# A change to a kernel

A Trainium2 kernel in raw Bass. Each change is traced through the code before it is run; then its result is given, and at the end why.

## The inputs

From the reference program:

~~~python
D_MODEL = 1024
BATCH = 1
SEQ = 128
DEPTH = 1
DEC_BATCH = 1
DEC_SEQ = 512
PAST_LEN = 128
F32 = jnp.float32
GRID_W = 64
EPS = 1e-6
FNET_W = 256
FNET_GROUPS = 4
LRU_W = 256
LRU_BLOCKS = 4
LRU_CONV = 4
LRU_C = 8.0
SC_W = 256
SC_CONV = 3
MLA_HEADS = 8
Q_LORA = 384
KV_LORA = 256
NOPE = 64
ROPE = 32
V_DIM = 64
QK_DIM = NOPE + ROPE
MLA_OUT = MLA_HEADS * V_DIM
N_FREQ = ROPE // 4
ROPE_BASE = 10000.0
ATTN_SCALE = QK_DIM ** -0.5
Q_BLOCK = 128
N_BRANCH = 4
IN_WIDTHS = (FNET_W, LRU_W, LRU_W, SC_W, SC_W, SC_W, Q_LORA, KV_LORA, ROPE)
D_IN = FNET_W + 2 * LRU_W + 3 * SC_W + Q_LORA + KV_LORA + ROPE
N_GROUPS = 4
EXP_PER_GROUP = 8
N_EXPERTS = N_GROUPS * EXP_PER_GROUP
TOP_K = 2
D_EXPERT = 256
kernel_name = 'hybrid_diffusion_prefix_trunk_step'
~~~

The reference program's inputs, by name, type and shape:

~~~text
x_prompt: float32 [1, 128, 1024]
x_sample: float32 [1, 512, 1024]
cache_ckv: float32 [1, 1, 128, 256]
cache_krope: float32 [1, 1, 128, 32]
state_rglru: float32 [1, 1, 2, 256]
c: float32 [1, 1024]
c_ctx: float32 [1024]
norm1_g: float32 [1, 1024]
norm2_g: float32 [1, 1024]
w_ada: float32 [1, 1024, 6144]
b_ada: float32 [1, 6144]
w_in: float32 [1, 1024, 2208]
lru_conv: float32 [1, 4, 256]
lru_wa: float32 [1, 2, 4, 64, 64]
lru_ba: float32 [1, 2, 256]
lru_wx: float32 [1, 2, 4, 64, 64]
lru_bx: float32 [1, 2, 256]
lru_lam: float32 [1, 2, 256]
sc_conv: float32 [1, 3, 256]
g_qa: float32 [1, 384]
w_qb: float32 [1, 384, 8, 96]
g_kva: float32 [1, 256]
w_kvb: float32 [1, 256, 8, 128]
g_qn: float32 [1, 96]
g_kn: float32 [1, 96]
w_pf: float32 [1, 256, 1024]
w_pl: float32 [1, 256, 1024]
w_ps: float32 [1, 256, 1024]
w_pm: float32 [1, 512, 1024]
w_gate: float32 [1, 1024, 4096]
w_out: float32 [1, 1024, 1024]
w_gr: float32 [1, 1024, 4]
b_gr: float32 [1, 4]
w_er: float32 [1, 1024, 32]
b_er: float32 [1, 32]
w1: float32 [1, 32, 1024, 256]
w3: float32 [1, 32, 1024, 256]
w2: float32 [1, 32, 256, 1024]
~~~

## The kernel

This version passes the check below. Parts that the changes do not touch are left out, as marked.

~~~python
from contextlib import ExitStack
import numpy as np
import concourse.bass as bass
from concourse import mybir
P = 128
D = 1024
KD = D // P
NLAT = 512
NCTX = 128
NT = NLAT + NCTX
TT = NT // P
LT = NLAT // P
# ... lines 13 to 16 left out
NOPE, ROPE, VD = 64, 32, 64
QK = NOPE + ROPE
HALF = ROPE // 2
# ... lines 20 to 24 left out
EPS = 1e-6
ADA = 6 * D // P
ADA_CHUNKS = 12
NG, NE8, NE = 4, 8, 32
FE = 256
C = 64
PAIRS = NE // 2
XCH = (2 * NT - 1) // C
XBLOCK = 4
NX = P
MAIN = NE * C
XCOLS = (XCH + 1) // 2
TCOLS = PAIRS + XCOLS
LOGITS = NG + NE
# ... lines 39 to 48 left out
RING = 4096
EW = KD * 2 * FE + 2 * D
# ... lines 51 to 64 left out
CONST, NCONST = columns([("ident", P), ("tri", P), ("cos", LT * HALF), ("sin", LT * HALF), ("rev4", NG),
                         ("rev8", NE8), ("ebase", NE), ("xio", NX), ("tok", TT), ("cs64", 2 * P),
                         ("dftc", 2 * P)])
ROWS, NROWS = columns([("gk", ROPE), ("gq", ROPE), ("br", LOGITS)])
TINY, NTINY = columns([("ss1", TT), ("ss2", 2 * TT), ("ssq", 2 * TT), ("sskr", KT), ("rs", 16), ("mhalf", 10),
# ... lines 70 to 73 left out
FRONT = [(n, 1) for n in ("ar0", "ar2", "ada_a0", "xt0", "xt1", "xt2", "xt3", "ar1", "ar3", "xt4", "xt5", "ada_a1",
                          "xt6", "xt7",
                          "xl0", "xl1", "ar4", "c0", "c1", "ar5", "xs0", "l00r", "l00i", "xs1", "ar6",
                          "gl0", "l01r", "l01i", "gl1", "ar7", "b0", "l10r", "l10i", "b1", "ar8", "uf0", "ar9",
                          "l11r", "l11i", "uf1", "ar10", "fa0", "fa1", "fa2", "fa3", "fa4", "ar11", "fy0", "fy1",
# ... lines 79 to 86 stand in the diff
def drained_count(n):
    return sum(d for i, (_, d) in enumerate(FRONT[:n + 1]) if i % 4 == n % 4)
LAST_IN_SLOT = [drained_count(max(i for i in range(len(FRONT)) if i % 4 == s)) for s in range(4)]
# ... lines 90 to 93 left out
USE = {n: (slot, i) for slot, names in enumerate(RING_USES) for i, n in enumerate(names)}
LAST_JOB = {"win0": "c1", "win1": "gl1", "win2": "uf1", "dft": "fy1", "qkvA": "qkv4", "qkvB": "qkv4", "wq": "q4"}
UNITS = [(2 * p + j, t) for p in range(H // 2) for t in range(TT) for j in range(2)]
# ... lines 97 to 109 stand in the diff
HK, HT = KD // 2, NT // 2
GATE_UNITS = KD // 2 * 4
def build(nc, a, out):
    ctx = ExitStack()
    with ctx:
        def sb(name, n, dt=F32):
            return ctx.enter_context(nc.sbuf_tensor(name, [P, n], dt))
        def sem(name):
            return ctx.enter_context(nc.semaphore(name))
        def view(t, at, *shape):
# ... lines 120 to 123 left out
            return v.rearrange(f"p ({' '.join(names)}) -> p {' '.join(names)}",
                               **{x: s for x, s in zip(names[1:], shape[1:])})
        psum = ctx.enter_context(nc.psum_tensor("psum", [P, 4, 1024], F32))
# ... lines 127 to 130 left out
        x1 = view(r_h, 0, TT, D)
# ... lines 132 to 139 left out
        y_sb = view(r_bv, EW, 2, D)
# ... lines 141 to 158 left out
        gate_e = view(r_t, 2 * FE, 2, FE)
# ... lines 160 to 200 left out
        h2 = [h2_homes[t % H2_EARLY] for t in range(TT)]
        wexp = [[x[:, 0:W13], x[:, W13:EW]] for x in (r_a, r_c, r_w, r_ys, r_bv)]
# ... lines 203 to 207 left out
        xgT = [view(r_ckv, 0, KD, P), view(r_lru, 0, KD, P)]
# ... lines 209 to 221 left out
        shift_diag = view(r_sc, 2, 2, LOGITS)[0:LOGITS]
# ... lines 223 to 227 left out
        ones = sb("ones", P)
        adasum = view(sb("adasum", 16), 0, 8, 2)
        tab = view(sb("tab", TCOLS * 3, I32), 0, TCOLS, 3)
        xinfo = sb("xinfo", XCH + XBLOCK, I32)
# ... lines 232 to 256 left out
        def tiny(name, i=0, n=None):
            lo, hi = TINY[name]
            return tinys[:, lo + i:(lo + i + n) if n else hi]
# ... lines 260 to 275 left out
        h2_d = nc.dram_tensor("h2_scratch", [NT, D], F32, kind="Internal").ap()
        table_d = nc.dram_tensor("table_scratch", [2 * (TCOLS - PAIRS) + XBLOCK, C, 3], I32, kind="Internal").ap()
        loaded = {n: sem("loaded_" + n) for n in ("cond", "cols", "x0", "x1", "consts", "rows", "lruw", "cache", "wr", "wkv",
# ... lines 279 to 281 left out
        filled = sem("front_filled")
# ... lines 283 to 335 left out
        s_wo = sem("wout_filled")
        s_x1 = sem("x1_ready")
        s_sq2 = sem("x1_squares")
        s_var = sem("variance_ready")
        s_r2 = sem("rstd2_ready")
        s_h2 = sem("h2_ready")
        s_h2d = [sem("h2_early_stored"), sem("h2_late_stored")]
# ... lines 343 to 346 left out
        s_wb = sem("shift_diagonal_ready")
# ... lines 348 to 351 left out
        s_cum = sem("counts_ready")
        s_pre = sem("prefix_filled")
        s_cnt = sem("totals_filled")
        s_cntd = sem("totals_taken")
        s_slot = sem("slots_ready")
# ... lines 357 to 361 left out
        s_xtab = sem("overflow_table_ready")
        s_over = sem("overflow_stored")
        w13_loaded = [sem(f"w13_loaded{i}") for i in range(NBUF)]
        w2_loaded = [sem(f"w2_loaded{i}") for i in range(NBUF)]
        s_x1d = sem("x1_stored")
        s_gl = sem("slot_g2_begun")
        s_g2 = sem("slot_g2_ready")
        xg_loaded = [sem(f"xg_loaded{i}") for i in range(2)]
        s_xT = sem("xgT_filled")
        s_xTd = sem("xgT_ready")
        s_A = sem("hidden_filled")
        s_eth = sem("expert_tanh")
        s_e1 = sem("expert_gated")
        s_hid = sem("hidden_ready")
        s_hf = sem("hiddenT_filled")
# ... lines 377 to 383 stand in the diff
                                          sem("x_gated"), sem("x_hidden_ready"))
        x_hf, x_hT = sem("x_hiddenT_filled"), sem("x_hiddenT_ready")
        x_pause, x_go = sem("x_paused"), sem("x_chunk_may_start")
        x_g2 = sem("x_slot_g2")
        x_Y, x_yd, x_st = sem("x_yfilled"), sem("x_ytaken"), sem("x_stored")
        act_step, dve_step, pool_step = sem("act_step"), sem("dve_step"), sem("pool_step")
# ... lines 390 to 396 left out
        def take(eng, name):
            eng.wait_ge(filled, filled_count(name))
# ... lines 399 to 411 left out
        def ring_wait(eng, name):
            slot, i = USE[name]
            eng.wait_ge(ring_loaded[slot], 16 * (i + 1))
# ... lines 415 to 427 left out
        def _(sp):
            def load(name, dst, src):
                sp.dma_start(dst, src).then_inc(loaded[name], 16)
            def ring_free(name):
                slot, i = USE[name]
                if i:
                    before = RING_USES[slot][i - 1]
                    sp.wait_ge(filled, filled_count(LAST_JOB.get(before, before.replace("ada", "ar"))))
            def ring(name, src):
                ring_free(name)
                slot, _ = USE[name]
                sp.dma_start(wring[slot][:, 0:src.shape[1]], src).then_inc(ring_loaded[slot], 16)
# ... lines 440 to 452 left out
            sp.wait_ge(filled, filled_count(f"xt{KD - 1}"))
# ... lines 454 to 471 left out
            def gate_unit(u):
                i, b = divmod(u, 4)
                lo, hi = BRANCH[b]
                slot = r_w[:, u % 2 * RING:u % 2 * RING + 3 * D]
                for j in range(2):
                    sp.dma_start(slot[:, j * D:(j + 1) * D], a["w_gate"][2 * i + j, :, b * D:(b + 1) * D]) \
                        .then_inc(unit_loaded[u % 2], 16)
                    sp.dma_start(slot[:, 2 * D + j * (hi - lo) * P:2 * D + (j + 1) * (hi - lo) * P],
                                 a["w_br"][2 * i + j, :, lo * P:hi * P]).then_inc(unit_loaded[u % 2], 16)
# ... lines 481 to 491 left out
            def load_w13(i):
                u, e = STREAM[i]
                w = (a["w_e"][bass.ds(e_x, 1), :, 0:W13].rearrange("a p n -> (a p) n") if e is None
                     else a["w_e"][e, :, 0:W13])
                sp.dma_start(wexp[i % NBUF][0], w).then_inc(w13_loaded[i % NBUF], 16)
            def load_w2(i, parts=None):
                u, e = STREAM[i]
                homes = wexp[i % NBUF][1:]
                width = 2 * D // len(homes)
                for n in range(len(homes)) if parts is None else parts:
                    cut = slice(W13 + n * width, W13 + (n + 1) * width)
                    w = (a["w_e"][bass.ds(e_x, 1), :, cut].rearrange("a p n -> (a p) n") if e is None
                         else a["w_e"][e, :, cut])
                    sp.dma_start(homes[n], w).then_inc(w2_loaded[i % NBUF], 16)
            for e in range(2):
                load_w13(e)
                load_w2(e)
# ... lines 509 to 515 left out
            sp.wait_ge(s_mdone, GATE_UNITS)
            sp.wait_ge(s_rowsd, 16)
# ... lines 518 to 533 stand in the diff
            sp.wait_ge(s_x1d, 16 * TT)
# ... lines 535 to 549 stand in the diff
                    load_w13(i)
                if u and AFTER[u - 1]:
                    sp.wait_ge(s_Y, u)
                    for i in AFTER[u - 1]:
                        load_w2(i)
            def load_chunk(x):
                sp.wait_ge(x_go, x)
                sp.wait_ge(s_over, 32)
                e = sp.value_load(xinfo[0:1, bass.ds(x, 1)], min_val=0, max_val=NE - 1)
                sp.dma_start(xtab[0:C, :], table_d[bass.ds(x, 1), :, :].rearrange("a p k -> (a p) k")) \
                    .then_inc(x_idx, 16)
# ... lines 561 to 567 stand in the diff
        def _(pe):
            mm, flip = nc.tensor.matmul, nc.tensor.transpose
            def begin(name):
                n = JOB[name]
                if n >= 4:
                    pe.wait_ge(drained[n % 4], drained_count(n - 4))
                return psum[:, n % 4, :]
            def both(o, w, x, **flags):
                mm(o[:, 0:NLAT], w, x[:, 0:NLAT], **flags)
                return mm(o[:, NLAT:NT], w, x[:, NLAT:NT], **flags)
            def modulation(ch):
                w = ring_wait(pe, f"ada{ch}").rearrange("p (k n) -> p k n", k=KD)
                o = begin(f"ar{ch}")
                for kk in range(2):
                    for j in range(4):
                        ins = mm(o[32 * j:32 * (j + 1), 0:512], scond32[:, 2 * j + kk, :], w[:, 2 * j + kk, :],
                                 start=(kk == 0), stop=(kk == 1))
                ins.then_inc(filled, 1)
            def modulation_T(name, chunks):
                o = begin(name)
# ... lines 588 to 592 left out
                ins.then_inc(filled, 1)
            def tokens_T(k):
# ... lines 595 to 597 left out
                ins.then_inc(filled, 1)
# ... lines 599 to 613 left out
            def wide_z(name):
# ... lines 615 to 619 left out
                ins.then_inc(filled, 1)
            def lru_gates(d, j):
                for x in range(2):
# ... lines 623 to 625 left out
                    both(o, lruw[:, (d * 2 + x) * 2 + j, :], xc[:, j, :], start=True, stop=True).then_inc(filled, 1)
# ... lines 627 to 651 left out
            for t in range(TT):
# ... lines 653 to 656 left out
                ins.then_inc(filled, 1)
# ... lines 658 to 660 left out
            wc = const("dftc").rearrange("p (s n) -> p s n", s=2)
            for j in range(2):
# ... lines 663 to 670 left out
                ins.then_inc(filled, 1)
            def qkv(t):
# ... lines 673 to 678 left out
                ins.then_inc(filled, 1)
            def latents_T(t):
# ... lines 681 to 684 left out
                ins.then_inc(filled, 1)
# ... lines 686 to 692 left out
            def keys_values(t):
# ... lines 694 to 704 left out
                ins.then_inc(filled, 1)
            def queries(t):
                o = begin(f"q{t}")
                w = ring_wait(pe, "wq")[:, 0:3 * H * QK].rearrange("p (k n) -> p k n", k=3)
                for k in range(3):
                    x = qcT[:, k, t * P:(t + 1) * P]
                    mm(o[:, 0:512], x, w[:, k, 0:512], start=(k == 0), stop=(k == 2))
                    ins = mm(o[:, 512:H * QK], x, w[:, k, 512:H * QK], start=(k == 0), stop=(k == 2))
                ins.then_inc(filled, 1)
            def heads_T(name, n):
                o = begin(name)
# ... lines 716 to 718 left out
                ins.then_inc(filled, 1)
            keys_values(0)
            latents_T(TT - 1)
            for t in range(1, KT):
                keys_values(t)
                heads_T(f"kt{t - 1}", t - 1)
                if t == 4:
                    o = begin("rt")
                    pe.wait_ge(s_mod1, 3)
                    flip(o[0:8 * KD, 0:P], rowsrc.rearrange("p i k -> p (i k)"), ident).then_inc(filled, 1)
                    o = begin("wb")
                    pe.wait_ge(loaded["wr"], 16)
# ... lines 731 to 745 stand in the diff
            def scores(i):
                h, t = UNITS[i]
# ... lines 748 to 750 left out
                if t < LT:
                    mm(o[:, 0:NLAT], q, kT[0:QK, h, 0:NLAT], start=True, stop=True)
                    ins = mm(o[:, NLAT:NT], q, kT[0:QK, h, NT:KEYS], start=True, stop=True)
                else:
                    ins = mm(o[:, 0:NCTX], q, kT[0:QK, h, NLAT:NT], start=True, stop=True)
# ... lines 756 to 810 left out
            for u in range(GATE_UNITS):
                lo, hi = BRANCH[u % 4]
# ... lines 813 to 815 left out
                wb = view(r_w, at + 2 * D, 2, hi - lo, P)
# ... lines 817 to 849 left out
            def output(t, n, ks):
                for k in ks:
                    w = ring_wait(pe, "woutA" if k < 4 else "woutB")
                    ins = mm(out_bank(t, n), merged[:, k, t * P:(t + 1) * P],
                             w[:, (k % 4) * D + n * 512:(k % 4) * D + (n + 1) * 512], start=(k == 0), stop=(k == KD - 1))
                if k == KD - 1:
                    ins.then_inc(s_wo, 1)
            def x1_T(t, h):
                pe.wait_ge(s_x1, 2 * t + h + 1)
                if t:
                    pe.wait_ge(s_htd, 2 * t + h - 1)
                for k in range(KD // 2):
                    at = h * 512 + k * P
                    ins = flip(psum[:, 3, at:at + P], x1[:, t, at:at + P], ident)
                ins.then_inc(s_ht, 1)
            def logits(t, h):
                pe.wait_ge(s_htd, 2 * t + h + 1)
                pe.wait_ge(s_wr, 1 if t < LT else 2)
                if t >= 2:
                    pe.wait_ge(s_lgd, t - 1)
                for k in range(KD // 2):
                    ins = mm(psum[:, 2, t % 2 * 512:t % 2 * 512 + LOGITS], xT[h][:, k, :], w_rm[t // LT][h][:, k, :],
                             start=(h == 0 and k == 0), stop=(h == 1 and k == KD // 2 - 1))
                ins.then_inc(s_lg, 1)
            def counts_ahead(t):
                pe.wait_ge(s_cum, t + 1)
                mm(psum[:, 1, t * NE:(t + 1) * NE], ones[:, :], part("cum", t), start=True, stop=False)
            def prefix(t):
                pe.wait_ge(s_onehot, t + 1)
                mm(psum[:, 1, t * NE:(t + 1) * NE], tri, part("msum", t), start=False, stop=True).then_inc(s_pre, 1)
            def table(t):
                pe.wait_ge(s_sel, t + 1)
                for i in range(2):
                    ins = mm(psum[:, 1, 512:512 + 3 * PAIRS], part_hot[t][:, i, :],
                             col_hot[:, i, t].rearrange("p c k -> p (c k)"), start=(t == 0 and i == 0),
                             stop=(t == TT - 1 and i == 1))
                return ins
            pe.wait_ge(s_mdone, GATE_UNITS)
            for t in range(2):
                for n in range(2):
# ... lines 890 to 954 stand in the diff
            mm(psum[:, 1, TT * NE:(TT + 1) * NE], ones[:, :], part("cum", TT), start=True, stop=True).then_inc(s_cnt, 1)
            def rows_T(x):
# ... lines 957 to 964 stand in the diff
                return ins
            def hidden_T(slot, x):
                for f in range(2):
                    ins = flip(psum[:, slot, 512 + f * P:512 + (f + 1) * P], x[:, f * P:(f + 1) * P], ident)
                return ins
            def project(halves):
                for n in range(2):
                    for f in range(2):
                        for lo, homes, hid in halves:
                            w = homes[f] if len(homes) == 2 else homes[0][:, f * D:(f + 1) * D]
                            ins = mm(psum[lo:lo + C, 2, n * 512:(n + 1) * 512], hid[:, f, :],
                                     w[:, n * 512:(n + 1) * 512], start=(f == 0), stop=(f == 1))
                return ins
            def pair_T(p):
                pe.wait_ge(xg_loaded[p % 2], 16 * (p // 2 + 1))
                rows_T(xg[:, p % 2, :]).then_inc(s_xT, 1)
            def hidden_of(u):
# ... lines 982 to 989 stand in the diff
            pair_T(1)
            pe.wait_ge(s_xsel, 1)
            for j in range(2 * TT):
                ins = mm(psum[:, 2, 512:512 + 3 * XCOLS], x_part_hot[:, j, :],
                         r3("xcol", 3 * XCOLS)[:, j, :], start=(j == 0), stop=(j == 2 * TT - 1))
            ins.then_inc(s_xtabf, 1)
            for u in range(LAST + 1):
                if u < LAST:
                    hidden_of(u + 1)
# ... lines 999 to 1006 stand in the diff
                if u:
                    pe.wait_ge(s_yd, u)
                pe.wait_ge(s_hT, u + 1)
                project([(lo, wexp[i % NBUF][1:], hT[:, u % 2, :, lo:lo + C]) for lo, i in zip((0, C), AT[u])]) \
                    .then_inc(s_Y, 1)
                if u != LAST - 1:
                    continue
                pe.wait_ge(s_yd, LAST)
                pe.wait_ge(s_slot, 1)
                n_x = pe.value_load(xinfo[0:1, XCH:XCH + 1], min_val=1, max_val=XCH)
                def chunk(x):
# ... lines 1018 to 1021 left out
                    hidden(3, [(0, x_wexp, x_xgT)]).then_inc(x_A, 1)
                    pe.wait_ge(x_h, x)
                    hidden_T(3, x_gate).then_inc(x_hf, 1)
# ... lines 1025 to 1027 left out
                overflow(pe, n_x, chunk)
        @block.scalar
        def _(act):
# ... lines 1031 to 1037 left out
            for t in range(TT):
                if t == 3:
                    act.wait_ge(loaded["x1"], 16)
# ... lines 1041 to 1204 left out
            def squares(t, h):
                act.wait_ge(s_x1, 2 * t + h + 1)
                if t or h:
                    act.wait_ge(s_sq2, 2 * t + h)
                A(view(r_y, 2 * D + 512, 512), x1[:, t, h * 512:(h + 1) * 512], ACT.Square, scale=D ** -0.5,
                  accum_out=tiny("ss2", 2 * t + h, 1)).then_inc(s_sq2, 1)
            def take_x1T(t, h):
                act.wait_ge(s_ht, 2 * t + h + 1)
                if t:
                    act.wait_ge(s_lg, 2 * t + h - 1)
                A(xT[h], psum[:, 3, h * 512:(h + 1) * 512].rearrange("p (k n) -> p k n", k=KD // 2), ACT.Copy) \
                    .then_inc(s_htd, 1)
            def router_exps(t):
                act.wait_ge(s_rexp, 2 * t + 1)
                A(r("e4"), r("e4"), ACT.Exp, accum_out=top(2)).then_inc(s_ract, 1)
# ... lines 1220 to 1248 stand in the diff
                act.wait_ge(s_xT, p + 1)
                A(xgT[p % 2], psum[:, 0, :].rearrange("p (k n) -> p k n", k=KD), ACT.Copy).then_inc(s_xTd, 1)
            def hidden_act(u):
                act.wait_ge(s_A, u + 1)
                A(gate_e[:, u % 2, :], psum[:, H_SLOT[u % 2], 0:FE], ACT.Tanh, scale=0.5).then_inc(s_eth, 1)
# ... lines 1254 to 1256 left out
            act.wait_ge(s_xtab, 2)
            hidden_act(0)
            for p in range(LAST + 1):
                if p < LAST:
                    hidden_act(p + 1)
                if p + 2 <= LAST:
# ... lines 1263 to 1265 left out
                for n in range(2):
                    A(slot_g2[n], g2_row[:, 0, n * 512:(n + 1) * 512], ACT.Copy,
                      scale=pair_w[:, TAB_COL[p], 0:1]).then_inc(s_gl, 1)
                if p != LAST - 1:
                    continue
                act.wait_ge(s_slot, 1)
                n_x = act.value_load(xinfo[0:1, XCH:XCH + 1], min_val=1, max_val=XCH)
                def chunk(x):
# ... lines 1274 to 1277 left out
                    A(x_gate[0:C, :], psum[0:C, 3, 0:FE], ACT.Tanh, scale=0.5).then_inc(x_th, 1)
# ... lines 1279 to 1282 left out
        def _(dve):
# ... lines 1284 to 1286 left out
            v.memset(ones[:, :], 1.0).then_inc(s_set, 1)
# ... lines 1288 to 1461 left out
            v.tensor_scalar(tiny("sskr"), tiny("sskr"), EPS, None, ALU.add).then_inc(s_ksq, 1)
# ... lines 1463 to 1470 left out
            def take_rows():
                o = take(dve, "rt")
                v.tensor_copy(rowsT[0:8 * KD, :], o[0:8 * KD, 0:P]).then_inc(drain("rt"), 1)
                wait_drained(dve, "rt")
                dve.sem_inc(s_rowsT, 1)
                o = take(dve, "wb")
                v.tensor_copy(shift_col, o[0:LOGITS, 0:2]).then_inc(drain("wb"), 1)
                wait_drained(dve, "wb")
                v.tensor_scalar(shift_diag[:, 0, :], ident[0:LOGITS, 0:LOGITS], shift_col[:, 0:1], None, ALU.mult)
                v.tensor_scalar(shift_diag[:, 1, :], ident[0:LOGITS, 0:LOGITS], shift_col[:, 1:2], None, ALU.mult) \
                    .then_inc(s_wb, 1)
            def take_shift():
                o = take(dve, "wc")
                dve.wait_ge(loaded["rows"], 16)
                v.tensor_tensor(shift_row, o[:, 0:2 * LOGITS].rearrange("p (i n) -> p i n", i=2),
                                spread(row("br"), 1, 2), ALU.add).then_inc(drain("wc"), 1)
            def keys_dve(t):
                o, b = take(dve, f"vk{t}"), t % 2
                if t >= 2:
                    dve.wait_ge(filled, filled_count(f"kt{t - 2}"))
# ... lines 1491 to 1507 left out
            def queries_dve(t):
                n = KT + t
                o, b = take(dve, f"q{t}"), n % 2
                dve.wait_ge(filled, filled_count(f"kt{n - 2}" if n - 2 < KT else f"qt{n - 2 - KT}"))
# ... lines 1512 to 1524 left out
            def take_queries(t):
                o = take(dve, f"qt{t}")
                v.tensor_scalar(qT[0:QK, :, t * P:(t + 1) * P], o[0:QK, :].rearrange("p (h n) -> p h n", h=H),
# ... lines 1528 to 1536 stand in the diff
                dve.wait_ge(s_S, i + 1)
                v.tensor_reduce(tiny("nmx", i % 2, 1), psum[:, i % 2, 0:w], AX.X, ALU.max,
                                negate=True).then_inc(s_nmx, 1)
# ... lines 1540 to 1611 left out
            m4 = r("m").rearrange("p (i t n) -> p i t n", i=2, n=NE)
            def residual(t, h):
                k, n = t // LT, slice(h * 512, (h + 1) * 512)
                dve.wait_ge(s_wo, 2 * t + h + 1)
                step(v.tensor_tensor(wide2, psum[:, 1 if t == 1 else 0, n], g1_row[:, k, n], ALU.mult))
                v.tensor_tensor(x1[:, t, n], x1[:, t, n], wide2, ALU.add).then_inc(s_x1, 1)
                dve.wait_ge(s_x1, 2 * t + h + 1)
# ... lines 1619 to 1628 stand in the diff
            def first_of_max(x, best, eq, count, hot):
                step(v.tensor_scalar(eq, x, best, None, ALU.is_equal))
                step(v.tensor_tensor_scan(count, r("one"), eq, 0.0, ALU.mult, ALU.add))
                step(v.scalar_tensor_tensor(out=hot, in0=count, scalar=1.0, in1=eq, op0=ALU.is_equal, op1=ALU.mult))
            def select(t):
                lg, lm = r("lg"), r("lm")
                dve.wait_ge(s_lg, 2 * t + 2)
                v.scalar_tensor_tensor(out=lg, in0=psum[:, 2, t % 2 * 512:t % 2 * 512 + LOGITS],
                                       scalar=tiny("ss2", 2 * t, 1), in1=shift_row[:, t // LT, :], op0=ALU.mult,
# ... lines 1638 to 1641 left out
                step(v.tensor_scalar(r("q4"), lg[:, 0:NG], top(4), None, ALU.is_equal))
                step(v.tensor_tensor_scan(r("c4"), r("one")[:, 0:NG], r("q4"), 0.0, ALU.mult, ALU.add))
                step(v.scalar_tensor_tensor(out=r("c4"), in0=r("q4"), scalar=-2.0, in1=r("c4"), op0=ALU.mult, op1=ALU.add))
                step(v.tensor_scalar(r("pen"), r("c4"), -0.5, -BIG, ALU.is_gt, ALU.mult))
                step(v.tensor_tensor(lm.rearrange("p (g e) -> p g e", g=NG),
                                     lg[:, NG:LOGITS].rearrange("p (g e) -> p g e", g=NG), spread(r("pen"), 2, NE8),
# ... lines 1648 to 1657 left out
            def weights(t):
# ... lines 1659 to 1666 left out
                step(v.tensor_tensor(col_hot[:, :, t], spread(r3("hot", PAIRS), 3, 3),
                                     spread(info2[:, :, t, :], 2, PAIRS), ALU.mult))
            def places(t):
                dve.wait_ge(s_pre, t + 1)
                step(v.tensor_tensor(r3("mul", NE), m4[:, :, t, :], spread(psum[:, 1, t * NE:(t + 1) * NE], 1, 2), ALU.mult))
                step(v.tensor_reduce(r("top")[:, 6:8], r3("mul", NE), AX.X, ALU.add))
                v.tensor_tensor(part_hot[t], spread(r("rank_m"), 1, 2), spread(r("top")[:, 6:8], 2, P), ALU.is_equal) \
                    .then_inc(s_sel, 1)
            odd = r("parity").rearrange("p (g h e) -> p g h e", h=2, e=NE8)[:, :, 1, :]
            first_cum = part("cum", 0)[0:1, :].rearrange("p (g h e) -> p g h e", h=2, e=NE8)[:, :, 1, :]
# ... lines 1677 to 1683 left out
            step(v.tensor_scalar(r("rank_m"), rank_of, float(C), TAKEN - C, ALU.is_ge, ALU.mult))
            step(v.tensor_tensor(r("rank_m"), r("rank_m"), rank_of, ALU.add))
            dve.wait_ge(loaded["xres"], 16)
            dve.wait_ge(loaded["g1r"], 16)
            dve.wait_ge(loaded["m2r"], 32)
# ... lines 1689 to 1717 stand in the diff
            places(4)
            dve.wait_ge(s_tabf, 1)
            filled_tab = psum[:, 1, 512:512 + 3 * PAIRS].rearrange("p (c k) -> p c k", k=3)
            v.tensor_scalar(tab[:, 0:PAIRS, 0:1], filled_tab[:, :, 0:1], -1.0, None, ALU.add).then_inc(s_tab, 1)
            v.tensor_copy(pair_w[:, 0:PAIRS, :], filled_tab[:, :, 1:3]).then_inc(s_tab, 1)
            over9 = r_sq[:, 0:9 * NE].rearrange("p (n j) -> p n j", j=9)
            mul2, cmp = r_sq[:, 0:2 * TT * NE], r_sq[:, 0:XCH * NE].rearrange("p (x n) -> p x n", n=NE)
            xio = const("xio")
            dve.wait_ge(s_cnt, 1)
            v.tensor_tensor(r3("pre", NE), psum[:, 1, 0:TT * NE].rearrange("p (t n) -> p t n", n=NE),
                            spread(r("parity"), 1, TT), ALU.subtract).then_inc(s_cntd, 1)
            v.tensor_tensor(r("n"), psum[:, 1, TT * NE:(TT + 1) * NE], r("parity"), ALU.subtract).then_inc(s_cntd, 1)
            dve.wait_ge(s_cntd, 2)
            step(v.scalar_tensor_tensor(out=over9, in0=spread(xio[:, 1:10], 1, NE), scalar=float(C),
# ... lines 1732 to 1735 left out
            step(v.tensor_scalar(r("db"), r("db"), float(C), -float(C), ALU.mult, ALU.add))
            step(v.tensor_scalar(r("t3"), r("pre"), float(C), AWAY, ALU.is_lt, ALU.mult))
            step(v.tensor_tensor(r("t3"), r("t3"), r("pre"), ALU.add))
            step(v.tensor_tensor(r3("t3", NE), r3("t3", NE), spread(r("db"), 1, TT), ALU.add))
# ... lines 1740 to 1749 left out
            step(v.tensor_tensor(hot, ge[:, :, 0:XCOLS], ge[:, :, 1:XCOLS + 1], ALU.subtract))
            step(v.tensor_tensor(cmp, spread(r("incl"), 1, XCH), spread(xio[:, 0:XCH], 2, NE), ALU.is_le))
            step(v.tensor_reduce(r("xe"), cmp[:, :, 0:NE - 1], AX.X, ALU.add))
            v.tensor_copy(xinfo[:, 0:XCH], r("xe"))
            v.tensor_scalar(xinfo[:, XCH:XCH + 1], r("incl")[:, NE - 1:NE], 1.0, None, ALU.max).then_inc(s_slot, 1)
            v.tensor_tensor(x_part_hot, spread(rank_of, 1, 2 * TT), spread(r("part"), 2, P), ALU.is_equal)
            v.tensor_tensor(r("xcol").rearrange("p (j c k) -> p j c k", c=XCOLS, k=3), spread(hot, 3, 3),
                            spread(info, 2, XCOLS), ALU.mult).then_inc(s_xsel, 1)
            dve.wait_ge(s_xtabf, 1)
            x_tab = psum[:, 2, 512:512 + 3 * XCOLS].rearrange("p (c k) -> p c k", k=3)
            v.tensor_scalar(tab[:, PAIRS:TCOLS, 0:1], x_tab[:, :, 0:1], -1.0, None, ALU.add).then_inc(s_xtab, 1)
            v.tensor_copy(pair_w[:, PAIRS:TCOLS, :], x_tab[:, :, 1:3]).then_inc(s_xtab, 1)
            dve.wait_ge(loaded["g2r"], 16)
            dve.wait_ge(s_tab, 2)
            def hidden_dve(u):
                o, x = psum[:, H_SLOT[u % 2], :], gate_e[:, u % 2, :]
                dve.wait_ge(s_eth, u + 1)
                v.scalar_tensor_tensor(out=x, in0=x, scalar=1.0, in1=o[:, 0:FE], op0=ALU.add, op1=ALU.mult) \
                    .then_inc(s_e1, 1)
                dve.wait_ge(s_e1, u + 1)
# ... lines 1770 to 1787 stand in the diff
                    ins = v.tensor_tensor(y_sb[:, p % 2, n * 512:(n + 1) * 512],
                                          psum[:, 2, n * 512:(n + 1) * 512], slot_g2[n], ALU.mult)
                ins.then_inc(s_yd, 1)
                if p != LAST - 1:
                    continue
                dve.wait_ge(s_slot, 1)
                n_x = dve.value_load(xinfo[0:1, XCH:XCH + 1], min_val=1, max_val=XCH)
                def chunk(x):
                    dve.wait_ge(x_th, x)
                    v.scalar_tensor_tensor(out=x_gate[0:C, :], in0=x_gate[0:C, :], scalar=1.0,
                                           in1=psum[0:C, 3, 0:FE], op0=ALU.add, op1=ALU.mult).then_inc(x_g, 1)
                    dve.wait_ge(x_g, x)
                    v.tensor_tensor(x_gate[0:C, :], x_gate[0:C, :], psum[0:C, 3, FE:2 * FE], ALU.mult) \
                        .then_inc(x_h, 1)
                    dve.wait_ge(x_hf, x)
                    v.tensor_copy(x_hT_sb, psum[:, 3, 512:512 + 2 * P]
                                  .rearrange("p (f n) -> p f n", f=2)[:, :, 0:C]).then_inc(x_hT, 1)
                    for n in range(2):
                        ins = v.tensor_scalar(slot_g2[n][0:C, :], g2_row[0:C, 0, n * 512:(n + 1) * 512],
                                              x_wt[0:C, 0:1], None, ALU.mult)
# ... lines 1808 to 1823 left out
        def _(pool):
# ... lines 1825 to 1863 left out
            halves = (kr_rot[:, 0:LT, 0:HALF], kr_rot[:, 0:LT, HALF:ROPE])
# ... lines 1865 to 1885 left out
            pool.wait_ge(filled, filled_count("qt4"))
# ... lines 1887 to 1895 left out
            pool.wait_ge(filled, filled_count("wb"))
# ... lines 1897 to 1916 left out
            for t in range(TT):
                pool.wait_ge(s_var, t + 1)
                rstd(tiny("ss2", 2 * t, 1), 1, s_r2, add_eps=False)
            def gather(dst, idx, done):
                pool.indirect_dma_start(dst, None, h2_d, bass.IndirectOffsetOnAxis(ap=idx, axis=0),
                                        bounds_check=NT - 1, oob_is_err=False).then_inc(done, 16)
            def scatter(src, idx, done):
                pool.indirect_dma_start(out["y"], bass.IndirectOffsetOnAxis(ap=idx, axis=0), src, None,
                                        bounds_check=NT - 1, oob_is_err=False, compute_op=ALU.add).then_inc(done, 16)
            def rows_of(u):
# ... lines 1927 to 1938 stand in the diff
            pool.wait_ge(s_h2d[1], 16 * (TT - H2_EARLY))
            pool.wait_ge(s_tab, 1)
            for u in range(LAST + 1):
                if u >= 2:
                    pool.wait_ge(s_xT, u - 1)
                if u == EXTRA:
                    pool.wait_ge(s_xtab, 1)
                n = rows_of(u)
                gather(xg[0:n, u % 2, :], tab[0:n, TAB_COL[u], 0:1], xg_loaded[u % 2])
                if u >= 3:
                    put_rows(u - 3)
            put_rows(LAST - 2)
            put_rows(LAST - 1)
# ... lines 1952 to 1958 stand in the diff
                pause(2).then_inc(x_pause, 1)
                gather(x_rows[0:C, :], xtab[0:C, 0:1], x_in)
# ... lines 1961 to 1963 left out
                scatter(x_rows[0:C, :], xtab[0:C, 0:1], x_st)
# ... lines 1965 to 1967 left out
            overflow(pool, n_x, chunk)
            put_rows(LAST)
# ... lines 1970 to 2063 left out
~~~

## The check

Each version is built for the chip and then run in the instruction-level simulator with its race detector on. The run must end, and the outputs must be finite and agree with the reference within bounds. A version can fail by a data race, a semaphore race, a deadlock, NaN or inf, wrong values, a read of memory that it has not written, or a refusal by the build. The simulator fills memory that was never written with NaN and refuses most reads of bytes that still belong to an earlier tile. The race detector takes semaphore waits and drains, with what follows from them, as order. Queue order serves between TensorE's matmuls and transposes, except in the row-tile case below; on another engine it does not order a compute instruction's write after an earlier compute instruction's read, whatever the distance. It also counts as data races, when nothing orders them, two engines on one PSUM bank and 32-partition quadrant, reads included; two matmuls from different row tiles of one tiling mode into one bank and quadrant; and two Pool instructions in which different Q7 cores both read or both write the same 16 partitions, the cores being counted from each operand's start partition. A wait on an engine's compute instruction covers its earlier compute instructions. Most reads of SBUF or PSUM bytes last written under another tensor's name are refused, padding included.

## Change 1, to the kernel above

~~~diff
--- before.py
+++ after.py
@@ -79,8 +79,8 @@
                           "qkv0", "ada_b0", "qkv1", "ct0", "ada_b1", "qkv2", "ct1", "ada_b2", "qkv3", "ct2", "ada_b3",
                           "qkv4", "ct3")]
 FRONT += [("vk0", 2), ("ct4", 1), ("vk1", 2), ("kt0", 1), ("vk2", 2), ("kt1", 1), ("vk3", 2), ("kt2", 1), ("vk4", 2),
-          ("kt3", 1), ("rt", 1), ("wb", 1), ("vk5", 2), ("kt4", 1), ("wc", 1), ("q0", 1), ("kt5", 1), ("q1", 1), ("qt0", 1), ("q2", 1), ("qt1", 1), ("q3", 1),
-          ("qt2", 1), ("q4", 1), ("qt3", 1), ("qt4", 1)]
+          ("kt3", 1), ("rt", 1), ("wb", 1), ("vk5", 2), ("kt4", 1), ("q0", 1), ("kt5", 1), ("q1", 1), ("qt0", 1), ("q2", 1), ("qt1", 1), ("q3", 1),
+          ("qt2", 1), ("q4", 1), ("qt3", 1), ("wc", 1), ("qt4", 1)]
 JOB = {n: i for i, (n, _) in enumerate(FRONT)}
 def filled_count(name):
     return JOB[name] + 1
@@ -97,13 +97,14 @@
 PER_PAIR = 2 * TT
 H2_EARLY = 3
 EXTRA = PAIRS // 2
-EXPERT = [NE8 * (2 * (v // (2 * NE8)) + v % 2) + v % (2 * NE8) // 2 for v in range(NE)]
+EXPERT = [NE8 * (2 * (v // 2 % 2) + v % 2) + v // 4 for v in range(NE)]
 UNITS_E = [(EXPERT[2 * p], EXPERT[2 * p + 1]) for p in range(PAIRS)]
 UNITS_E.insert(EXTRA, (None,))
 LAST = len(UNITS_E) - 1
 STREAM = [(u, e) for u, es in enumerate(UNITS_E) for e in es]
 AT = [[i for i, (w, _) in enumerate(STREAM) if w == u] for u in range(LAST + 1)]
-TAB_COL = [u if u < EXTRA else PAIRS if u == EXTRA else u - 1 for u in range(LAST + 1)]
+PAIR = [u if u < EXTRA else u - 1 for u in range(LAST + 1)]
+TAB_COL = [PAIRS if u == EXTRA else NE8 * (PAIR[u] % 2) + PAIR[u] // 2 for u in range(LAST + 1)]
 NBUF = 6
 H_SLOT = (1, 3)
 BRANCH = [(0, 2), (2, 4), (4, 6), (6, 10)]
@@ -377,7 +378,7 @@
         s_hT = sem("hiddenT_ready")
         s_Y = sem("y_filled")
         s_yd = sem("y_scaled")
-        y_stored = sem("y_added")
+        y_stored = [sem("even_y_added"), sem("odd_y_added")]
         s_out = sem("outputs_stored")
         x_idx, x_w, x_in = sem("x_index"), sem("x_weights"), sem("x_tokens")
         x_T, x_Td, x_A, x_th, x_g, x_h = (sem("x_filledT"), sem("x_readyT"), sem("x_hidden"), sem("x_tanh"),
@@ -518,16 +519,18 @@
             load("xres", x1, x_dram)
             for i, (n, dst) in enumerate((("g1r", g1_row), ("m2r", a2_row), ("m2r", b2_row), ("g2r", g2_row))):
                 load(n, dst, rows_d[2 * i:2 * i + 2, :].partition_broadcast(P))
-            for t in range(TT):
-                if t == TT - 1:
-                    sp.wait_ge(s_wo, 2 * TT)
-                    load_w13(2)
-                    load_w2(2)
+            for t in range(TT - 1):
                 sp.wait_ge(s_h2, t + 1)
                 sp.dma_start(h2_d[t * P:(t + 1) * P, :], h2[t]).then_inc(s_h2d[t >= H2_EARLY], 16)
                 sp.dma_start(out["y"][t * P:(t + 1) * P, :], x1[:, t, :]).then_inc(s_x1d, 16)
+            sp.wait_ge(s_wo, 2 * TT)
+            load_w13(2)
+            load_w2(2)
+            sp.wait_ge(s_h2, TT)
+            sp.dma_start(out["y"][(TT - 1) * P:TT * P, :], x1[:, TT - 1, :]).then_inc(s_x1d, 16)
             load_w13(3)
             load_w2(3)
+            sp.wait_ge(xg_loaded[0], 16)
             sp.wait_ge(s_h2d[1], 16 * (TT - H2_EARLY))
             load_w13(4)
             load_w2(4)
@@ -535,15 +538,16 @@
             sp.wait_ge(s_ht, 2 * TT)
             load_w13(5)
             load_w2(5)
-            sp.wait_ge(s_xtab, 2)
-            for h in range(2):
-                sp.dma_start(table_d[0:2 * XCOLS].rearrange("(c h) r k -> h r c k", h=2)[h], tab[h * C:(h + 1) * C, PAIRS:TCOLS, :]) \
-                    .then_inc(s_over, 16)
-            sp.wait_ge(s_slot, 1)
-            e_x = sp.value_load(xinfo[0:1, 0:1], min_val=0, max_val=NE - 1)
-            n_x = sp.value_load(xinfo[0:1, XCH:XCH + 1], min_val=1, max_val=XCH)
             AFTER = [[i + NBUF for i in AT[u] if i + NBUF < len(STREAM)] for u in range(LAST + 1)]
             for u in range(LAST + 1):
+                if u == 2:
+                    sp.wait_ge(s_xtab, 2)
+                    for h in range(2):
+                        sp.dma_start(table_d[0:2 * XCOLS].rearrange("(c h) r k -> h r c k", h=2)[h], tab[h * C:(h + 1) * C, PAIRS:TCOLS, :]) \
+                            .then_inc(s_over, 16)
+                    sp.wait_ge(s_slot, 1)
+                    e_x = sp.value_load(xinfo[0:1, 0:1], min_val=0, max_val=NE - 1)
+                    n_x = sp.value_load(xinfo[0:1, XCH:XCH + 1], min_val=1, max_val=XCH)
                 if AFTER[u]:
                     sp.wait_ge(s_A, u + 1)
                 for i in AFTER[u]:
@@ -561,7 +565,8 @@
                 sp.dma_start(x_wexp, a["w_e"][bass.ds(e, 1), :, :].rearrange("a p n -> (a p) n")).then_inc(x_w, 16)
             sp.wait_ge(s_Y, LAST)
             overflow(sp, n_x, load_chunk)
-            sp.wait_ge(y_stored, 16 * (LAST + 1))
+            sp.wait_ge(y_stored[0], 16 * (LAST // 2 + 1))
+            sp.wait_ge(y_stored[1], 16 * (LAST // 2))
             sp.wait_ge(s_x1d, 16 * TT)
             sp.wait_ge(s_out, 16 * 3)
         @block.tensor
@@ -731,15 +736,15 @@
                     for k in range(KD):
                         ins = mm(o[0:LOGITS, 0:2], w_r[:, k, :], rowsrc[:, 4:6, k], start=(k == 0), stop=(k == KD - 1))
                     ins.then_inc(filled, 1)
-            o = begin("wc")
-            pe.wait_ge(s_wb, 1)
-            mm(o[:, 0:2 * LOGITS], ones[0:LOGITS, :], shift_diag.rearrange("p i n -> p (i n)"), start=True, stop=True) \
-                .then_inc(filled, 1)
             queries(0)
             heads_T("kt5", KT - 1)
             for t in range(1, TT):
                 queries(t)
                 heads_T(f"qt{t - 1}", KT + t - 1)
+            o = begin("wc")
+            pe.wait_ge(s_wb, 1)
+            mm(o[:, 0:2 * LOGITS], ones[0:LOGITS, :], shift_diag.rearrange("p i n -> p (i n)"), start=True, stop=True) \
+                .then_inc(filled, 1)
             heads_T("qt4", KT + TT - 1)
             for s in range(4):
                 pe.wait_ge(drained[s], LAST_IN_SLOT[s])
@@ -890,65 +895,67 @@
                     output(t, n, range(0, 4))
             output(0, 0, range(4, 8))
             output(0, 1, range(4, 8))
-            output(1, 0, range(4, 8))
             x1_T(0, 0)
+            output(1, 0, (4, 5))
             x1_T(0, 1)
-            output(1, 1, range(4, 8))
+            output(1, 0, (6, 7))
             logits(0, 0)
+            output(1, 1, (4, 5))
+            x1_T(1, 0)
             logits(0, 1)
+            output(1, 1, (6, 7))
             pe.wait_ge(s_x1, 1)
             output(2, 0, (0, 1))
-            x1_T(1, 0)
+            logits(1, 0)
+            output(2, 0, (2, 3, 4, 5))
             x1_T(1, 1)
-            output(2, 0, (2, 3))
-            logits(1, 0)
-            logits(1, 1)
-            output(2, 0, range(4, 8))
+            output(2, 0, (6, 7))
             pe.wait_ge(s_x1, 2)
             output(2, 1, (0, 1))
-            x1_T(2, 0)
-            output(2, 1, (2, 3))
-            logits(2, 0)
+            logits(1, 1)
             counts_ahead(0)
             prefix(0)
-            output(2, 1, range(4, 8))
-            table(0)
+            output(2, 1, (2, 3, 4, 5))
+            x1_T(2, 0)
+            output(2, 1, (6, 7))
             pe.wait_ge(s_x1, 5)
             output(3, 0, (0, 1))
+            logits(2, 0)
+            table(0)
+            output(3, 0, (2, 3, 4, 5))
             x1_T(2, 1)
-            output(3, 0, (2, 3))
+            output(3, 0, (6, 7))
+            pe.wait_ge(s_x1, 6)
+            output(3, 1, (0, 1))
             logits(2, 1)
             counts_ahead(1)
             prefix(1)
-            output(3, 0, range(4, 8))
+            output(3, 1, (2, 3, 4, 5))
+            x1_T(3, 0)
+            output(3, 1, (6, 7))
+            pe.wait_ge(s_x1, 7)
+            output(4, 0, (0, 1))
+            logits(3, 0)
             table(1)
-            pe.wait_ge(s_x1, 6)
-            output(3, 1, (0, 1))
-            x1_T(3, 0)
-            output(3, 1, (2, 3))
-            logits(3, 0)
-            output(3, 1, range(4, 8))
+            output(4, 0, (2, 3, 4, 5))
+            x1_T(3, 1)
+            output(4, 0, (6, 7))
+            pe.wait_ge(s_x1, 8)
+            output(4, 1, (0, 1))
+            logits(3, 1)
             counts_ahead(2)
             prefix(2)
-            pe.wait_ge(s_x1, 7)
-            output(4, 0, (0, 1))
-            x1_T(3, 1)
-            output(4, 0, (2, 3))
-            logits(3, 1)
+            output(4, 1, (2, 3, 4, 5))
+            x1_T(4, 0)
             table(2)
-            output(4, 0, range(4, 8))
-            pe.wait_ge(s_x1, 8)
-            output(4, 1, (0, 1))
-            x1_T(4, 0)
-            output(4, 1, (2, 3))
+            output(4, 1, (6, 7))
             logits(4, 0)
             counts_ahead(3)
             prefix(3)
-            output(4, 1, range(4, 8))
-            table(3)
             x1_T(4, 1)
             counts_ahead(4)
             logits(4, 1)
+            table(3)
             prefix(4)
             table(4).then_inc(s_tabf, 1)
             pe.wait_ge(s_cum, TT + 1)
@@ -957,8 +964,8 @@
                 for k in range(KD):
                     ins = flip(psum[:, 0, k * P:(k + 1) * P], x[:, k * P:(k + 1) * P], ident)
                 return ins
-            def hidden(slot, halves):
-                for k in range(KD):
+            def hidden(slot, halves, ks=range(KD)):
+                for k in ks:
                     for lo, w, xT in halves:
                         ins = mm(psum[lo:lo + C, slot, 0:2 * FE], xT[:, k, :], w[:, k * 2 * FE:(k + 1) * 2 * FE],
                                  start=(k == 0), stop=(k == KD - 1))
@@ -982,8 +989,12 @@
                 for i in AT[u]:
                     pe.wait_ge(w13_loaded[i % NBUF], 16 * (i // NBUF + 1))
                 pe.wait_ge(s_xTd, u + 1)
-                hidden(H_SLOT[u % 2], [(lo, wexp[i % NBUF][0], xgT[u % 2][:, :, lo:lo + C])
-                                       for lo, i in zip((0, C), AT[u])]).then_inc(s_A, 1)
+                halves = [(lo, wexp[i % NBUF][0], xgT[u % 2][:, :, lo:lo + C]) for lo, i in zip((0, C), AT[u])]
+                hidden(H_SLOT[u % 2], halves, range(0, KD // 2))
+                if u:
+                    pe.wait_ge(s_hid, u)
+                    hidden_T(H_SLOT[(u - 1) % 2], gate_e[:, (u - 1) % 2, :]).then_inc(s_hf, 1)
+                hidden(H_SLOT[u % 2], halves, range(KD // 2, KD)).then_inc(s_A, 1)
             pair_T(0)
             pe.wait_ge(s_cntd, 2)
             hidden_of(0)
@@ -999,8 +1010,9 @@
                 if u + 2 <= LAST:
                     pe.wait_ge(s_xTd, u + 2)
                     pair_T(u + 2)
-                pe.wait_ge(s_hid, u + 1)
-                hidden_T(H_SLOT[u % 2], gate_e[:, u % 2, :]).then_inc(s_hf, 1)
+                if u == LAST:
+                    pe.wait_ge(s_hid, u + 1)
+                    hidden_T(H_SLOT[u % 2], gate_e[:, u % 2, :]).then_inc(s_hf, 1)
                 for i in AT[u]:
                     n = len(wexp[i % NBUF]) - 1
                     pe.wait_ge(w2_loaded[i % NBUF], 16 * n * (i // NBUF + 1))
@@ -1220,29 +1232,31 @@
                 act.wait_ge(s_rexp, 2 * t + 2)
                 A(top(3), top(0), ACT.Exp, bias=top(1), scale=-1.0).then_inc(s_ract, 1)
             squares(0, 0)
+            take_x1T(0, 0)
             squares(0, 1)
+            take_x1T(0, 1)
             squares(1, 0)
-            take_x1T(0, 0)
-            take_x1T(0, 1)
+            take_x1T(1, 0)
             squares(1, 1)
             router_exps(0)
-            take_x1T(1, 0)
             take_x1T(1, 1)
+            squares(2, 0)
             router_exps(1)
-            squares(2, 0)
             take_x1T(2, 0)
             squares(2, 1)
             take_x1T(2, 1)
+            squares(3, 0)
             router_exps(2)
-            squares(3, 0)
             take_x1T(3, 0)
             squares(3, 1)
             take_x1T(3, 1)
+            squares(4, 0)
             router_exps(3)
-            squares(4, 0)
             take_x1T(4, 0)
             squares(4, 1)
             take_x1T(4, 1)
+            act.wait_ge(s_h2, TT)
+            act.dma_start(h2_d[(TT - 1) * P:TT * P, :], h2[TT - 1]).then_inc(s_h2d[1], 16)
             router_exps(4)
             act.wait_ge(s_tab, 2)
             def take_pair_T(p):
@@ -1528,9 +1542,9 @@
                                 tiny("gcol")[0:QK, :], None, ALU.mult).then_inc(drain(f"qt{t}"), 1)
             for t in range(KT):
                 keys_dve(t)
-            take_shift()
             for t in range(TT):
                 queries_dve(t)
+            take_shift()
             take_queries(TT - 1)
             def maxima(i):
                 w = NT if UNITS[i][1] < LT else NCTX
@@ -1619,10 +1633,12 @@
                 if t >= H2_EARLY:
                     dve.wait_ge(s_h2d[0], 16 * H2_EARLY)
                 step(v.tensor_tensor(h2[t][:, n], x1[:, t, n], a2_row[:, k, n], ALU.mult))
+            def variance(t):
+                dve.wait_ge(s_sq2, 2 * t + 2)
+                v.tensor_scalar(tiny("ss2", 2 * t, 1), tiny("ss2", 2 * t, 1), tiny("ss2", 2 * t + 1, 1), EPS, ALU.add,
+                                ALU.add).then_inc(s_var, 1)
             def modulated(t):
-                dve.wait_ge(s_sq2, 2 * t + 2)
                 ss = tiny("ss2", 2 * t, 1)
-                v.tensor_scalar(ss, ss, tiny("ss2", 2 * t + 1, 1), EPS, ALU.add, ALU.add).then_inc(s_var, 1)
                 dve.wait_ge(s_r2, t + 1)
                 v.scalar_tensor_tensor(out=h2[t], in0=h2[t], scalar=ss, in1=b2_row[:, t // LT, :], op0=ALU.mult,
                                        op1=ALU.add).then_inc(s_h2, 1)
@@ -1689,29 +1705,34 @@
             residual(0, 0)
             residual(0, 1)
             residual(1, 0)
+            variance(0)
             modulated(0)
             residual(1, 1)
             select(0)
+            variance(1)
             modulated(1)
             weights(0)
+            residual(2, 0)
+            places(0)
             select(1)
-            residual(2, 0)
+            residual(2, 1)
             weights(1)
-            places(0)
-            residual(2, 1)
+            variance(2)
             modulated(2)
+            residual(3, 0)
             places(1)
             select(2)
-            residual(3, 0)
+            residual(3, 1)
             weights(2)
-            residual(3, 1)
+            variance(3)
+            modulated(3)
+            residual(4, 0)
             places(2)
-            modulated(3)
             select(3)
-            residual(4, 0)
+            residual(4, 1)
             weights(3)
+            variance(4)
             places(3)
-            residual(4, 1)
             modulated(4)
             select(4)
             weights(4)
@@ -1770,18 +1791,18 @@
                 v.tensor_tensor(x, x, o[:, FE:2 * FE], ALU.mult).then_inc(s_hid, 1)
             hidden_dve(0)
             for p in range(LAST + 1):
-                if p < LAST:
-                    hidden_dve(p + 1)
                 dve.wait_ge(s_hf, p + 1)
                 v.tensor_copy(hT[:, p % 2, :, :], psum[:, H_SLOT[p % 2], 512:512 + 2 * P]
                               .rearrange("p (f n) -> p f n", f=2)).then_inc(s_hT, 1)
+                if p < LAST:
+                    hidden_dve(p + 1)
                 dve.wait_ge(s_gl, 2 * (p + 1))
                 for n in range(2):
                     v.scalar_tensor_tensor(out=slot_g2[n], in0=g2_row[:, 1, n * 512:(n + 1) * 512],
                                            scalar=pair_w[:, TAB_COL[p], 1:2], in1=slot_g2[n], op0=ALU.mult,
                                            op1=ALU.add).then_inc(s_g2, 1)
                 if p >= 2:
-                    dve.wait_ge(y_stored, 16 * (p - 1))
+                    dve.wait_ge(y_stored[p % 2], 16 * (p // 2))
                 dve.wait_ge(s_Y, p + 1)
                 dve.wait_ge(s_g2, 2 * (p + 1))
                 for n in range(2):
@@ -1927,12 +1948,14 @@
                 return C if u == EXTRA else P
             def put_rows(u):
                 pool.wait_ge(s_yd, u + 1)
-                if u:
-                    pool.wait_ge(y_stored, 16 * u)
+                if u < 2:
+                    pool.wait_ge(s_x1d, 16 * TT)
                 else:
-                    pool.wait_ge(s_x1d, 16 * TT)
+                    pool.wait_ge(y_stored[u % 2], 16 * (u // 2))
+                if u in (EXTRA, EXTRA + 1):
+                    pool.wait_ge(y_stored[(u - 1) % 2], 16 * ((u + 1) // 2))
                 n = rows_of(u)
-                scatter(y_sb[0:n, u % 2, :], tab[0:n, TAB_COL[u], 0:1], y_stored)
+                scatter(y_sb[0:n, u % 2, :], tab[0:n, TAB_COL[u], 0:1], y_stored[u % 2])
             pool.wait_ge(s_wo, 2 * TT)
             step(g.memset(xg, 0.0))
             pool.wait_ge(s_h2d[0], 16 * H2_EARLY)
@@ -1952,7 +1975,8 @@
             pool.wait_ge(s_slot, 1)
             n_x = pool.value_load(xinfo[0:1, XCH:XCH + 1], min_val=1, max_val=XCH)
             pool.sem_inc(x_pause, 1)
-            pool.wait_ge(y_stored, 16 * LAST)
+            for i in range(2):
+                pool.wait_ge(y_stored[i], 16 * (LAST // 2))
             def chunk(x):
                 pool.wait_ge(x_idx, x * 16)
                 pool.wait_ge(x_pause, 2 * x - 1)
~~~

### Trace

1. Hunks in order.
- FRONT: job "wc" moves from before q0 to between qt3 and qt4.
- EXPERT, PAIR and TAB_COL: new pair order and its table columns.
- y_stored becomes two semaphores.
- SP: the last h2 store leaves its loop, load 2 precedes the wait for s_h2 5, a wait on xg_loaded[0] is added, and the overflow table store and value loads move to u == 2. The final waits are split by parity.
- PE front: wc is emitted after q4/qt3.
- PE router phase: output, x1_T, logits, counts_ahead, prefix and table are re-interleaved over PSUM slots 0 to 3.
- PE experts: `hidden` is split over k and hidden_T(u-1) goes between the halves.
- ACT: squares/take_x1T/router_exps are reordered and ACT issues the h2[4] store.
- DVE: take_shift is later, `variance` is separate, the router phase is reordered, the hT copy precedes hidden_dve(p+1), and y_stored is indexed.
- Pool: put_rows waits and the overflow wait change.

2. wc. FRONT now reads q0, kt5, q1, qt0, q2, qt1, q3, qt2, q4, qt3, wc, qt4. PE issues exactly that order. DVE calls take_shift after queries_dve(4) and before take_queries(4), which agrees. Counts come from JOB, so they follow. What else uses r_sc in the meantime is in left-out lines.

3. Table columns. For pair p, EXPERT gives 8·2·(p%2)+p//2 and that plus 8. p=0: (0,8), column 0. p=1: (16,24), column 8. p=15: (23,31), column 8+7=15. The old order was column 8g+e for experts (16g+e, 16g+8+e), so the map is right. u=9 has PAIR 8: experts (4,12), column 4. u=8 keeps column PAIRS. Weights and tokens stay matched.

4. e_x. Unit 8 is STREAM[16], and 16-6=10 belongs to unit 5, so load_w13(16) runs at u=5, after e_x is set at u=2. No call with e None is earlier. s_xtab and s_slot need PE only as far as s_xtabf, after hidden_of(0) and pair_T(1), and nothing there waits on SP's u=2 work.

5. y_stored counts. DVE p=2 waits [0]≥16 (unit 0), p=3 waits [1]≥16 (unit 1), p=16 waits [0]≥128 (eight even units). put_rows(8) adds [1]≥64 (units 1,3,5,7). put_rows(9) adds [0]≥80 (0,2,4,6,8). The end wants 144 and 128, which is 9 even and 8 odd units. All exact.

6. Are two accumulating scatters now in flight together on one row? The Trainium skill's page on DMA says an accumulate reads and later writes, so an overlapping one is lost. Units u-1 and u hold groups {0,1} and {2,3} in turn, also across unit 8, where explicit waits stand. select keeps one group per token through `pen`, so filled indices are disjoint. Values are safe. Whether the detector compares whole tensors here is not shown, so this stays a risk.

7. h2[4] on ACT. ACT waits s_h2≥5, and modulated(4) precedes select(4) on DVE, so router_exps(4) afterwards is no cycle. s_h2d[1] is waited only at its full 32. SP's xg_loaded[0]≥16 can be met only by gather 0, because gather 2 waits s_xT≥1, which follows PE's own wait for gather 0.

8. Expert pipeline. hidden_of(1) fills bank 6, waits s_hid 1, transposes unit 0 into bank 3, then finishes. DVE p=0 waits s_hf 1, copies, then hidden_dve(1). Last: hidden_of(16) transposes unit 15, and u==16 transposes its own. ACT overwrites gate_e of u-1 only after s_A u+2, which follows that hidden_T on PE. The transposes go to another bank than the open accumulation. No cycle, no lost bits.

9. Router phase, deadlock. PE: x1_T(0,0) needs s_x1 1; x1_T(1,0) needs s_x1 3 from s_wo 3, already issued. logits(1,1) needs htd 4, so ACT past router_exps(0), which needs select(0) (s_lg 2, issued); DVE's variance(1) needs squares(1,1), ahead of router_exps(0) on ACT. Middle: weights(1) follows residual(2,1), so s_wo 6; PE reaches it with s_x1 5 and htd 3. Last: weights(3) follows residual(4,1), so s_wo 10; PE needs only x1_T(4,0) and table(2) before it. No cycle.

10. Bank 2 (slot 1, columns 0 to 511). PE writes 32 columns there per counts_ahead/prefix, and DVE's places(t) reads `psum[:, 1, t * NE:(t + 1) * NE]` from it. Is each counts_ahead(t+1) after the places(t) read? table(t) waits `s_sel, t + 1`, the increment at the end of places(t).
- t=0: table(0) stands before counts_ahead(1). Ordered.
- t=1: table(1) is in the output(4,0) stretch, counts_ahead(2) later. Ordered.
- t=2: table(2) precedes output(4,1,(6,7)), then counts_ahead(3). Ordered.
- t=3: PE runs prefix(3), x1_T(4,1), counts_ahead(4), logits(4,1), table(3). The s_sel≥4 wait now comes after counts_ahead(4). The old code had table(3) before it.

11. Does another wait cover t=3? x1_T(4,1) waits s_x1≥10 (residual(4,1)) and s_htd≥8 (take_x1T(3,1)). DVE's order is residual(4,1), weights(3), variance(4), places(3), so neither follows places(3). counts_ahead(4) waits s_cum≥5. That increment is in left-out lines. It cannot be as late as select(4), since select(4) waits s_lg 10 and logits(4,1) follows counts_ahead(4). The printed places, variance and modulated do not raise it. It needs the msum of tile 3, so it belongs with select(3)/weights(3) or a Pool helper fed by them, none of which follows places(3).

12. So prefix(3) raises s_pre to 4, DVE may read columns 96 to 127 of bank 2, and PE may write columns 128 to 159 of it, on all four quadrants, with nothing between. The Trainium skill's PSUM page makes any two engines on one bank and quadrant a collision even at disjoint columns. variance(4), which needs squares(4,1) from ACT, even delays places(3) past the point where PE has s_x1 10.

13. Other banks. table(0) starts bank 3 after s_x1≥4, hence after residual(1,1). logits(2,0) waits s_lgd≥1. output(3,0) waits s_x1 5, output(4,1) s_x1 8. These are ordered.

14. Weighing: counts, columns and waits elsewhere agree, and no deadlock is seen. The scatters are a possible second race in the same class, but later. The met-first fault is counts_ahead(4) against places(3) on PSUM bank 2. The forecast is a data race; the remaining doubt is the unseen line that raises s_cum.

Verdict before the run: it fails with a data race (chance of passing: 10 in 100).

### Result

The version failed with a data race.

~~~text
PsumBankConflict: PSUM bank conflict (core 0): DVE READ(psum) and the earlier PE WRITE(psum) both use PSUM bank 2, partitions 0-31, and nothing orders them: the earlier instruction is PE instruction #1786 and engine DVE is only synchronized with PE instructions through #1781.
Prior Instruction I-2943 :  PE Matmult wait:S[counts_ready]>=5 out=[dt.float32@psum_set+1152:[[4096, 128], [1, 32]]] in=[dt.float32@r_bv_set+6900:[[8480, 128], [1, 32]], dt.float32@ones_set:[[128, 128], [1, 128]]] start_tensor_calc=True stop_tensor_calc=False tile_size=(128, 128) tile_position=(0, 0) 
Current Instruction I-6178 : DVE TensorTensor wait:S[prefix_filled]>=4 out=[dt.float32@r_bv_set+6996:[[8480, 128], [1, 64]]] in=[dt.float32@r_bv_set+6388:[[8480, 128], [160, 2], [1, 32]], dt.float32@psum_set+1120:[[4096, 128], [0, 2], [1, 32]]] op=AluOpType.mult  update:S[dve_step]++1
~~~

## Trying a fix

Steps 10 to 12 found it. PE instruction I-2943 is `counts_ahead(4)`, waiting `counts_ready` 5 and writing from element 1152; DVE's I-6178 is `places(3)`, waiting `prefix_filled` 4 and reading from 1120. PE must pass `table(3)`'s wait for `s_sel` 4 first; the other tiles already do.

~~~diff
--- before.py
+++ after.py
@@ -954,7 +954,7 @@
             prefix(3)
             x1_T(4, 1)
-            counts_ahead(4)
             logits(4, 1)
             table(3)
+            counts_ahead(4)
             prefix(4)
             table(4).then_inc(s_tabf, 1)
~~~

`table(3)` makes PE wait for `places(3)`, whose read of bank 2 is then over before `counts_ahead(4)` writes there. No cycle arises: `places(3)` needs `prefix(3)` and the residuals, all issued earlier, and `logits(4, 1)` keeps its place ahead. The count of every semaphore stays. The remaining risk is a hidden second fault, chiefly the two accumulating scatters now in flight on `out["y"]`, should the detector ignore their indices. Chance of passing: 75 in 100.

The patched version passed the check.

The passing run confirms that `s_sel` 4 before `counts_ahead(4)` orders the pair; it was not run on a chip. The patch cures the fault. It gives up only the issue of `counts_ahead(4)` ahead of `places(3)`; `x1_T(4, 1)` and `logits(4, 1)` still precede `table(3)`. "PE must pass `table(3)`'s wait" is too strong: the same wait placed directly before `counts_ahead(4)` would also order it. The try's list of what `places(3)` needs is incomplete: on DVE it also stands behind `weights(3)` and `variance(4)`, and `variance(4)` waits for `s_sq2` 10 from ACT. None of these waits for `table(3)` in the printed lines, and the run to the end shows that they are met. No other printed place needs mending.

## Why change 1 failed

The deciding rule is in the check's own terms and on the Trainium skill's page on PSUM: two engines on one bank and quadrant collide even at disjoint columns. Before the change, `table(3)` stood before `x1_T(4, 1)` and `counts_ahead(4)`, so its wait protected the read. On a chip an overlap raises `PSUM_COLLISION` and can return wrong read data. Whether the two overlap in time is not run.

The trace in hindsight. The forecast was right, and steps 10 to 12 decided it.

Step 9, "PE needs only x1_T(4,0) and table(2) before it", is false: before `output(4, 1, (6, 7))` PE also needs `s_x1` 8, `s_htd` 8 in `logits(3, 1)`, and `s_cum` 3 and `s_onehot` 3. Its "PE reaches it with s_x1 5 and htd 3" is false too: before `output(2, 1, (6, 7))` PE also needs `s_htd` 4 in `logits(1, 1)`, and `s_cum` 1 and `s_onehot` 1. These can still all be met, and the patched version ran to its end.

Step 11 placed the `s_cum` increment by inference from left-out lines; the message shows that its wait gave no order.

Step 6's doubt about overlapping scatters is in the patched version too, unchanged, and the checker accepts it there; on a chip it is not run.

To carry over. When matmuls are re-interleaved over one PSUM bank, take each PE write with each access by another engine to the same bank and 32-partition quadrant, even at disjoint columns, and name the wait that orders one after the other. Check the last trip separately, where a wait such as `s_sel` in `table(3)` may have slid behind the write.
